# A change to a kernel

A Trainium2 kernel in raw Bass. Each change is traced through the code before it is run; then its result is given, and at the end why.

## The inputs

From the reference program:

~~~python
D_MODEL = 1024
BATCH = 1
SEQ = 512
DEPTH = 2
CHUNK = 64
Q_BLOCK = 128
MEM_LEN = 256
BRANCH_D = D_MODEL // 2
N_BRANCH = 3
CONV_D = BRANCH_D
CONV_K = 31
DIFF_HEADS = 4
DIFF_DH = D_MODEL // 16
DIFF_VD = 2 * DIFF_DH
DIFF_D = DIFF_HEADS * DIFF_VD
GMLP_D = BRANCH_D
GMLP_GROUPS = 4
GMLP_GD = GMLP_D // GMLP_GROUPS
GMLP_CHUNK = 128
N_REL_BUCKETS = 32
REL_MAX_DIST = 128
XATTN_HEADS = 4
XATTN_DH = D_MODEL // 8
XATTN_D = XATTN_HEADS * XATTN_DH
D_FF = 2816
FFN_K = 3
EPS = 1e-6
NEG_INF = -1e30
COL_A = 2 * CONV_D
COL_QK = DIFF_HEADS * 2 * DIFF_DH
COL_V = DIFF_D
COL_C = 2 * GMLP_D
COL_G = N_BRANCH * D_MODEL
IN_COLS = COL_A + 2 * COL_QK + COL_V + COL_C + COL_G
SPLITS = (COL_A, COL_A + COL_QK, COL_A + 2 * COL_QK, COL_A + 2 * COL_QK + COL_V, COL_A + 2 * COL_QK + COL_V + COL_C)
kernel_name = 'hybrid_chunk_causal_encoder'
~~~

The reference program's inputs, by name, type and shape:

~~~text
x: float32 [1, 512, 1024]
mem: float32 [1, 256, 1024]
rel_bias: float32 [32, 4]
norm_mix_g: float32 [2, 1024]
w_in: float32 [2, 1024, 6656]
gate_b: float32 [2, 3, 1024]
conv_w: float32 [2, 31, 512]
conv_b: float32 [2, 512]
conv_ln_g: float32 [2, 512]
conv_ln_b: float32 [2, 512]
lam_q1: float32 [2, 64]
lam_k1: float32 [2, 64]
lam_q2: float32 [2, 64]
lam_k2: float32 [2, 64]
subln_g: float32 [2, 128]
gmlp_ln_g: float32 [2, 512]
gmlp_ln_b: float32 [2, 512]
w_s: float32 [2, 4, 128, 128]
b_s: float32 [2, 4, 128]
w_br: float32 [2, 3, 512, 1024]
w_out: float32 [2, 1024, 1024]
norm_xattn_g: float32 [2, 1024]
norm_mem_g: float32 [2, 1024]
w_xq: float32 [2, 1024, 512]
w_xkv: float32 [2, 1024, 1024]
w_xo: float32 [2, 512, 1024]
norm_ffn_g: float32 [2, 1024]
w_up: float32 [2, 1024, 5632]
ffn_conv_w: float32 [2, 3, 5632]
ffn_conv_b: float32 [2, 5632]
w_down: float32 [2, 2816, 1024]
norm_final_g: float32 [1024]
~~~

## The kernel

This version passes the check below. Parts that the changes do not touch are left out, as marked.

~~~python
import math
from contextlib import ExitStack
import numpy as np
import concourse.bass as bass
from concourse import mybir
F32 = mybir.dt.float32
F32R = mybir.dt.float32r
ALU = mybir.AluOpType
ACT = mybir.ActivationFunctionType
AX = mybir.AxisListType.X
P = 128
D, S, DEPTH, MEM = 1024, 512, 2, 256
KD = D // P
BR = 512
KB = BR // P
TB = S // P
MB = MEM // P
CONV_K = 31
PAD = CONV_K - 1
HEADS = 4
CHUNK = 64
FF = 2816
NF = FF // P
FF_GROUPS = ((0, 2), (2, 4), (6, 4), (10, 4), (14, 4), (18, 4))
UNIT = 2048
EPS = 1e-6
NEG = -1e30
NREL = S + P - 1
# ... lines 29 to 36 left out
NV = _n
def plan():
    seq = []
    u = 0
    def add(kind, arg, new_unit=True):
        nonlocal u
        if new_unit:
            u += 1
        seq.append((u - 1, kind, arg))
# ... lines 46 to 83 left out
    def ups(n):
        nonlocal up
        for _ in range(n):
            add("up", up)
            up += 1
    def down(g):
        for half in range(2):
            add("dn", (g, 4 * half))
            add("dn", (g, 4 * half + 2), False)
# ... lines 93 to 98 left out
ENTRIES = plan()
NU = ENTRIES[-1][0] + 1
NE = len(ENTRIES)
ENTRY_OF = {}
PAIR = []
PREV = []
FIRST_ON = {}
_holder = [None, None, None]
FIXED = {("xq", 0): 0, ("xq", 1): 1, ("xo", 0): 1, ("xo", 2): 2}
for _i, (_u, _kind, _arg) in enumerate(ENTRIES):
    ENTRY_OF[(_kind, _arg)] = _i
    if _kind == "xv":
        PAIR.append(3)
        PREV.append(None)
        continue
    _allowed = (0, 1, 2) if _u < 12 or _u > 27 else (0, 1)
    if (_kind, _arg) in FIXED:
        _allowed = (FIXED[_kind, _arg],)
    _pair = PAIR[-1] if _kind == "g2" else min(_allowed, key=lambda n: -1 if _holder[n] is None else _holder[n])
    PREV.append(None if _kind == "g2" else _holder[_pair])
    if PREV[-1] is None and _kind != "g2":
        FIRST_ON[_i] = _pair
    PAIR.append(_pair)
    _holder[_pair] = _i
LAST_ON = list(_holder)
TOTAL = DEPTH * NU
assert NU % 2 == 0
NORM_AT = (1, 0)
BY_ACT = {"w", "v", "xk", "xv"}
LAST_UP = max(_u for _u, _kind, _ in ENTRIES if _kind == "up")
LATE = (26, 31, 43, NU - 1)
CROSS = (39, 40, 41)
X_SCORES, X_TURNED, X_OUT = ((4, 5), (0, 1), (4, 5), (0, 1)), ((2, 3), (2, 3), (2, 3), (4, 5)), (0, 1, 6, 7)
POOL_TAILS = (*range(12), *range(44, 48), *range(51, NU - 4))
_kinds = {_u: _kind for _u, _kind, _ in ENTRIES}
BEFORE_EVAC = [_u for _u in range(NU) if _u < 32 and _u not in LATE]
AFTER_EVAC = [_u for _u in range(32, NU) if _u not in LATE and _u not in CROSS and _kinds[_u] != "up"]
BRANCH_OF = (2, 0, 1)
CLN = 13
YB_SPLIT = {20: (0, 1), 23: (2,), 26: (3,)}
MEM_SPLIT = {28: (0, 2), 29: (4,), 30: (6,)}
ATT0 = 13
ATT = {}
for _h in range(HEADS):
    ATT.setdefault(ATT0 + 3 * _h, []).append(("A", _h))
    ATT.setdefault(ATT0 + 3 * _h + 1, []).append(("B", _h))
    ATT.setdefault(ATT0 + 3 * _h + 2, []).append(("C", _h))
for _h in range(HEADS):
    ATT.setdefault(ATT0 + 3 * _h + 3, []).insert(0, ("D", _h))
    ATT.setdefault(ATT0 + 3 * _h + 4, []).insert(0, ("E", _h))
SO = [0, 128, 384, 768]
SC_AT = {(0, 0): (4, 384), (0, 1): (6, 0), (0, 2): (4, 0), (0, 3): (4, 0),
         (1, 0): (5, 384), (1, 1): (6, 256), (1, 2): (5, 0), (1, 3): (5, 0)}
TILES_OF = {"A": ((0, 1), (1, 2), (0, 2), (1, 0), (0, 0), (1, 1)), "B": ((0, 3), (1, 3))}
AO = [0, 512, 896, 1152]
AT_AT = [(4, 0), (5, 0), (6, 0), (6, 256)]
C_IN, C_OUT = (0, 1, 4, 5), (2, 3, 0, 6)
CONV_BANK = 6
_taps = [(_i + _n, _t) for _i in (0, 2) for _t in range(CONV_K) for _n in (0, 1)]
CONV_SLOT = {}
# ... lines 159 to 161 left out
def gate_at(pos, j):
    return 2 if (pos, j) == (2, 6) else 0
def gate_place(pos, j):
    return pos * 4 + j // 2
def of_unit(what, g):
    return ("unit", f"{what}{g}")
def tail_by_pool(g):
    return g >= 2 and (g - 2) % NU in POOL_TAILS
class Line:
    def __init__(self, name, sem, eng, counts):
        self.name, self.sem, self.eng, self.counts = name, sem, eng, counts
        self.n, self.part = 0, None
        self.marks = {}
    def begin(self, part):
        self.part = part
    def finish(self):
        self.counts.update(self.marks)
    def key(self, x):
        return x if isinstance(x, tuple) else (self.part, x)
    def done(self, ins, *labels):
        self.n += 1
        ins.then_inc(self.sem, 1)
        for x in labels:
            self.marks[self.key(x)] = (self.name, self.n)
        return ins
    def own(self, independent=0):
        if self.n > independent:
            self.eng.wait_ge(self.sem, self.n - independent)
    def at(self, *labels):
        if "strict" not in self.counts:
            return 1
        who = {self.counts[self.key(x)][0] for x in labels}
        assert len(who) == 1, labels
        return max(self.counts[self.key(x)][1] for x in labels)
    def need(self, sems, *labels):
        top = {}
        for x in labels:
            who, n = self.counts[self.key(x)] if "strict" in self.counts else (self.name, 0)
            top[who] = max(top.get(who, 0), n)
        for who, n in top.items():
            if n:
                self.eng.wait_ge(sems[who], n)
def build(nc, x_t, mem_t, units, pvec, bs, lam, w_st, rel_bias, onehot, ident_in, out, counts):
    ctx = ExitStack()
    with ctx:
        def sb(name, shape, dt=F32):
            return ctx.enter_context(nc.sbuf_tensor(name, shape, dt))
        def sem(name):
            return ctx.enter_context(nc.semaphore(name))
        x_hd = sb("x_hd", [P, KD, S], F32R)
        x_tl = sb("x_tl", [P, KD, S], F32R)
        w_hd = sb("w_hd", [P, 2, UNIT], F32R)
        w_tl = sb("w_tl", [P, 2, UNIT], F32R)
# ... lines 215 to 221 left out
        resid = sb("resid", [P, KD, S])
        q_sb, k_sb = resid[:, 0:4, :], resid[:, 4:8, :]
        cg = sb("cg", [P, KB + 3, PAD + S])
        merged = sb("merged", [P, KD, S])
# ... lines 226 to 231 left out
        sq = sb("sq", [P, 2, S])
        r_all = sq[:, 0, :]
        ssum = sb("ssum", [P, S])
        bias_t = sb("bias_t", [P, 2, S])
        pv_all = sb("pv_all", [P, DEPTH, NV])
        r0 = sb("r0", [P, S])
        wsbs = sb("wsbs", [P, 2, S])
        ident = sb("ident", [P, P])
        ones = sb("ones", [P, P])
# ... lines 241 to 246 left out
        ms, rs, rs0 = sb("ms", [P, 4])[:], sb("rs", [P, 4])[:], sb("rs0", [P, 4])[:]
# ... lines 248 to 261 left out
        ps = ctx.enter_context(nc.psum_tensor("ps", [P, 8, S], F32))
        misc = ps[:, 7, :]
        mem_sums = ps[:, 5, 384:384 + MB]
        strip_dram = nc.dram_tensor("strip_dram", (HEADS, NREL + 1), F32).ap()
        bias_rows = nc.dram_tensor("bias_rows", (HEADS, P * (NREL + 1)), F32).ap()
        bias_tiles = nc.dram_tensor("bias_tiles", (HEADS, P, S), F32).ap()
        wsbs_dram = nc.dram_tensor("wsbs_dram", (DEPTH, 2, P, S), F32).ap()
        resid_dram = nc.dram_tensor("resid_dram", (P, KD, S), F32).ap()
        tensor_done, vector_done = sem("tensor_done"), sem("vector_done")
        scalar_done, gpsimd_done = sem("scalar_done"), sem("gpsimd_done")
        SEMS = {"pe": tensor_done, "dve": vector_done, "act": scalar_done, "pool": gpsimd_done}
# ... lines 273 to 282 left out
        out_sent = sem("out_sent")
        vector_waited, gpsimd_waited = sem("vector_waited"), sem("gpsimd_waited")
        block = ctx.enter_context(nc.Block())
        def col(lay, name, i=0, n=1):
            c = _cols[name] + i
            return pv_all[:, lay, c:c + n]
        def banks(e):
            return 2 * PAIR[e]
        UNIT_KINDS = {}
        for e, (u, kind, arg) in enumerate(ENTRIES):
            UNIT_KINDS.setdefault(u, []).append((e, kind, arg))
        FIRST_OF = {u: es[0][0] for u, es in UNIT_KINDS.items()}
        LAST_OF = {u: [e for e, kind, _ in es if kind != "sv"][-1] for u, es in UNIT_KINDS.items()}
        @block.sync
        def _(sp):
            line = Line("sp", None, sp, counts)
            def load_x(n):
                sp.dma_start(resid[:, 2 * n:2 * n + 2, :], x_t[:, 2 * n:2 * n + 2, :]).then_inc(x_in[n], 16)
            half = UNIT // 2
            load_x(0)
            sp.dma_start(raw[:, 0, 0:half], units[0][:, 0:half]).then_inc(half_in, 16)
            load_x(1)
            sp.dma_start(raw[:, 0, half:UNIT], units[0][:, half:UNIT]).then_inc(weights_in[0], 16)
            load_x(2)
            load_x(3)
            sp.dma_start(raw[:, 1, :], units[1]).then_inc(weights_in[1], 16)
            sp.dma_start(ident[:], ident_in).then_inc(ident_loaded, 16)
            sp.dma_start(v_sb[:, 0:DEPTH, :], w_st).then_inc(ws_in, 16)
            sp.dma_start(v_sb[:, DEPTH:2 * DEPTH, :],
                         bs.rearrange("(o l) c -> o l c", o=1).to_broadcast([P, DEPTH, S])).then_inc(ws_in, 16)
            sp.dma_start(bias_t[:, 0, :].rearrange("p (l c) -> p l c", l=DEPTH),
                         lam.rearrange("(o l) c -> o l c", o=1).to_broadcast([P, DEPTH, 256])).then_inc(lam_in, 16)
            def prepare(g):
                if g == 2:
                    sp.wait_ge(vector_done, line.at((0, "strip_copied")))
                    sp.dma_start(strip_dram, strip).then_inc(strip_out, 16)
                if g == 3:
                    sp.wait_ge(strip_out, 16)
                    sp.dma_start(bias_rows.rearrange("h (p s) -> h p s", p=P),
                                 strip_dram.rearrange("h (o s) -> h o s", o=1).to_broadcast([HEADS, P, NREL + 1])
                                 ).then_inc(rows_out, 16)
                if g == 4:
                    sp.wait_ge(rows_out, 16)
                    for h in range(HEADS):
                        src = bias_rows[h, P - 1:P - 1 + (P - 1) * NREL + NREL].rearrange("(p s) -> p s", s=NREL)[:, 0:S]
                        sp.dma_start(bias_tiles[h], src).then_inc(tiles_out, 16)
                if g == 5:
                    sp.wait_ge(vector_done, line.at((0, f"bs{DEPTH - 1}_3")))
                    for lay in range(DEPTH):
                        sp.dma_start(wsbs_dram[lay, 0], v_sb[:, lay, :]).then_inc(wsbs_out, 16)
                        sp.dma_start(wsbs_dram[lay, 1], v_sb[:, DEPTH + lay, :]).then_inc(wsbs_out, 16)
                if g == 6:
                    sp.wait_ge(tiles_out, 16 * HEADS)
                    for h in range(HEADS):
                        sp.dma_start(bias_tiles[h, 0:CHUNK, S - CHUNK:S], neg_tile[:]).then_inc(masked_out, 16)
            for g in range(2, TOTAL):
                sp.wait_ge(gpsimd_done if tail_by_pool(g - 2) else vector_done, line.at(of_unit("tail", g - 2)))
                sp.dma_start(raw[:, g % 2, :], units[g]).then_inc(weights_in[g % 2], 16)
                prepare(g)
            for n in range(2):
                sp.wait_ge(weights_in[n], 16 * (TOTAL // 2))
            line.begin("end")
            for n in range(4):
                sp.wait_ge(vector_done, line.at(f"fin{2 * n + 1}"))
                sp.dma_start(out[:, 2 * n:2 * n + 2, :], resid[:, 2 * n:2 * n + 2, :]).then_inc(out_sent, 16)
            sp.wait_ge(out_sent, 16 * 4)
        @block.gpsimd
        def _(pool):
            line = Line("pool", gpsimd_done, pool, counts)
            def add_squares(tag, n, width=S):
                for t in range(n):
                    pool.wait_ge(scalar_done, line.at(f"{tag}_sq{t}"))
                    line.own()
                    if t:
                        first = sq[:, 0, 0:width] if t == 1 else ssum[:, 0:width]
                        line.done(pool.tensor_tensor(ssum[:, 0:width], first, sq[:, t % 2, 0:width], ALU.add),
                                  f"{tag}_sum{t}", *((f"{tag}_sum0",) if t == 1 else ()))
            def pool_tail(k):
                g = l * NU + k + 2
                if g >= TOTAL:
                    return
                pool.wait_ge(scalar_done, line.at(of_unit("head", g)))
                pool.wait_ge(tensor_done, line.at(of_unit("over", g - 2)))
                line.own()
                line.done(pool.tensor_tensor(w_tl[:, k % 2, :], raw[:, k % 2, :], w_hd[:, k % 2, :].bitcast(F32),
                                             ALU.subtract), of_unit("tail", g))
            def power(tag, dst, src, n):
                pool.wait_ge(vector_done, line.at(f"{tag}_ms"))
                line.own()
                line.done(pool.tensor_tensor(dst, src, half_neg[:, 0:n], ALU.pow), f"{tag}_rs")
            line.begin(0)
            line.done(pool.memset(half_neg[:], -0.5), "half_neg")
            line.done(pool.memset(ones[:], 1.0), "ones")
            line.done(pool.memset(neg_tile[:], NEG))
            line.done(pool.memset(strip, 0.0), "strip_clear")
            for l in range(DEPTH):
# ... lines 379 to 386 left out
                if l:
                    pool.wait_ge(vector_done, line.at("n0_tail7"))
                    pool.sem_inc(gpsimd_waited, 1)
                    pool.dma_start(resid_dram, resid[:]).then_inc(resid_out, 16)
                for k in POOL_TAILS[:12]:
                    pool_tail(k)
# ... lines 393 to 407 left out
                for h in range(HEADS):
# ... lines 409 to 414 left out
                        pool.wait_ge(vector_done, line.at("ya_tail3"))
                        pool.sem_inc(gpsimd_waited, 1)
                        pool.dma_start(memf, mem_t).then_inc(mem_in, 16)
                    if h == 2:
                        add_squares("mem", KD - 1, MEM)
                power("mem", rs[:, 0:MB], ms[:, 0:MB], MB)
                pool.wait_ge(vector_done, line.at("yb_tail3"))
                pool.sem_inc(gpsimd_waited, 1)
                if l:
                    pool.wait_ge(resid_out, 16 * l)
                pool.dma_start(resid[:], resid_dram if l else x_t).then_inc(resid_in, 16)
                for tag in ("r1", "r2"):
                    add_squares(tag, KD - 1)
                    power(tag, rs, ms, 4)
                for k in POOL_TAILS[12:]:
                    pool_tail(k)
            line.begin("end")
            power("r3", rs, ms, 4)
            line.finish()
        @block.scalar
        def _(act):
            line = Line("act", scalar_done, act, counts)
            onehot_t = tmp[0:32, 2:4, :].rearrange("p a b -> p (a b)")[:, 0:NREL]
            act.dma_start(pv_all[:], pvec).then_inc(pvec_in, 16)
            act.dma_start(onehot_t, onehot).then_inc(onehot_in, 16)
            act.dma_start(rb[:], rel_bias).then_inc(onehot_in, 16)
            line.begin(0)
            def op(out, in_, func=ACT.Copy, labels=(), needs=(), **kw):
                line.need(SEMS, *needs)
                line.own()
                line.done(act.activation(out, in_, func, **kw), *labels)
            def head_of_unit(g):
                act.wait_ge(weights_in[g % 2], 16 * (g // 2 + 1))
                op(w_hd[:, g % 2, :], raw[:, g % 2, :], labels=(of_unit("head", g),))
            def squares(tag, src, tiles, needs=lambda t: (), width=S):
                for t in tiles:
                    after = (f"{tag}_sum{t - 2}",) if t >= 2 else ()
                    op(sq[:, t % 2, 0:width], src(t), ACT.Square, (f"{tag}_sq{t}",), needs(t) + after)
            def first_head(lay, t, *after):
                op(x_hd[:, t, :], resid[:, t, :], ACT.Identity, ((lay, f"n0_head{t}"),), after,
                   scale=col(lay, "g_mix", t))
            def first_square(lay, tag, t, *after):
                op(sq[:, t % 2, :], resid[:, t, :], ACT.Square, ((lay, f"{tag}_sq{t}"),),
                   after + (((lay, f"{tag}_sum{t - 2}"),) if t >= 2 else ()))
            op(junk[:, 0:4], half_neg[:], ACT.Identity, needs=("half_neg",))
            act.wait_ge(pvec_in, 16)
            for t in range(KD):
                act.wait_ge(x_in[t // 2], 16)
                first_head(0, t)
            head_of_unit(1)
            for t in range(KD):
                first_square(0, "n0", t)
            def heads_of_x(tag, scale=1.0, src=None, tiles=range(KD), needs=()):
                for t in tiles:
                    source = tmp[:, t % 4, :] if src is None else src[:, t, :]
                    op(x_hd[:, t, :], source, labels=(f"{tag}_head{t}",), needs=(f"{tag}_src{t}",) + needs, scale=scale)
            def scaled_heads(tag, resid_tag, gains, tiles):
                for t in tiles:
                    op(x_hd[:, t, :], resid[:, t, :], ACT.Identity, (f"{tag}_head{t}",), (f"{resid_tag}_{t}",),
                       scale=col(l, gains, t))
            def next_head(k):
                g = l * NU + k + 2
                if g < TOTAL:
                    act.wait_ge(tensor_done, line.at(of_unit("used", g - 2)))
                    head_of_unit(g)
            def exps(h):
                scale = float(P) ** -0.5
                for qb in range(TB):
                    bank, c = X_SCORES[h][qb // 2], 4 * (h % 2) + qb
                    op(ex[:, h % 2, qb, :], ps[:, bank, MEM * (qb % 2):MEM * (qb % 2) + MEM], ACT.Exp,
                       (f"xexp{h}",), (f"xneg{h}",) + ((f"xT{h - 2}",) if h >= 2 else ()), scale=scale,
                       bias=mneg[:, c:c + 1], accum_out=sm[:, c:c + 1])
            def turned(h):
                b0 = X_TURNED[h][0]
                op(atx[h], ps[:, b0:b0 + 2, :], labels=(f"xat{h}",), needs=(f"xT{h}",))
            def values(i):
                e = ENTRY_OF["xv", i]
                act.wait_ge(tensor_done, line.at(f"e{e}"))
                op(vx[:, :, 256 * i:256 * i + 256], ps[:, 6 + i, :].rearrange("p (m e) -> p m e", m=MB),
                   labels=(f"ev{e}",), needs=("mem_tail7",))
            def cross_heads(h):
                op(y_hd[:, h, :], ps[:, X_OUT[h], :], labels=(f"yx_head{h}",), needs=(f"xpv{h}",))
            for l in range(DEPTH):
                line.begin(l)
                for k in range(NU):
                    for e, kind, arg in UNIT_KINDS[k]:
# ... lines 501 to 503 left out
                        if kind in BY_ACT and kind != "xv" or kind == "sv":
                            act.wait_ge(tensor_done, line.at(f"e{e}"))
                        both = ps[:, b:b + 2, :]
                        if kind == "ab":
# ... lines 508 to 577 left out
                    if k in (23, 24):
                        if k == 23:
                            act.wait_ge(mem_in, l * 16 + 16)
                        squares("mem", lambda t: memf[:, t, :], range(4 * (k - 23), 4 * (k - 23) + 4), width=MEM)
                    for t0 in MEM_SPLIT.get(k, ()):
# ... lines 583 to 591 left out
                    if k == 35:
                        act.wait_ge(tensor_done, line.at(of_unit("over", l * NU + 35)))
                        scaled_heads("n1", "r1", "g_x", range(KD))
                    if k == 39:
# ... lines 596 to 607 left out
                        turned(3)
                        values(1)
                        for h in range(HEADS):
                            cross_heads(h)
                        next_head(k)
                    if k in (42, 43):
                        for t in range(4 * (k - 42), 4 * (k - 42) + 4):
                            scaled_heads("n2", "r2", "g_ffn", (t,))
                            op(sq[:, t % 2, :], resid[:, t, :], ACT.Square, (f"r2_sq{t}",),
                               (f"r2_{t}",) + ((f"r2_sum{t - 2}",) if t >= 2 else ()))
                    if k >= NU - 2:
                        act.wait_ge(tensor_done, line.at(of_unit("over", l * NU + LAST_UP)))
                        for t in range(4 * (k - NU + 2), 4 * (k - NU + 2) + 4):
                            if l + 1 < DEPTH:
                                first_head(l + 1, t, f"r3_5_{t}")
                                first_square(l + 1, "n0", t)
                            else:
                                first_square("end", "r3", t, f"r3_5_{t}")
                    if k in LATE:
                        next_head(k)
                    if k == 2 and l == 0:
                        op(ld[:], ld[:], ACT.Exp, ("lam_exp",), ("lam_dot",))
            line.finish()
        @block.vector
        def _(dve):
            line = Line("dve", vector_done, dve, counts)
            def op(fn, *labels, needs=(), plain=False, independent=0):
                line.need(SEMS, *needs)
                line.own(independent)
                if plain:
                    dve.sem_inc(vector_waited, 1)
                line.done(fn(), *labels)
            def tail_of_unit(g):
                slot = g % 2
                if g < TOTAL:
                    op(lambda: dve.tensor_tensor(w_tl[:, slot, :], raw[:, slot, :], w_hd[:, slot, :].bitcast(F32),
                                                 ALU.subtract), of_unit("tail", g),
                       needs=(of_unit("head", g),) + ((of_unit("over", g - 2),) if g >= 2 else ()))
            def tail(dst, src, head, label, needs, scale=None):
                if scale is None:
                    op(lambda: dve.tensor_tensor(dst, src, head.bitcast(F32), ALU.subtract), label, needs=needs)
                else:
                    op(lambda: dve.scalar_tensor_tensor(dst, src, scale, head.bitcast(F32), ALU.mult, ALU.subtract),
                       label, needs=needs)
            def last_sum(tag, n, width=S):
                op(lambda: dve.tensor_tensor(ssum[:, 0:width], ssum[:, 0:width], sq[:, 1, 0:width], ALU.add),
                   f"{tag}_all", needs=(f"{tag}_sum{n - 2}", f"{tag}_sq{n - 1}"))
            def mean_square(tag, dst, n, width, label=None):
                op(lambda: dve.tensor_scalar(dst[:, 0:n], misc[:, 0:n], 1.0 / width, EPS, ALU.mult, ALU.add),
                   f"{tag}_ms", needs=(f"{tag}s",))
            def first_tail(lay, t):
                op(lambda: dve.scalar_tensor_tensor(x_tl[:, t, :], resid[:, t, :], col(lay, "g_mix", t),
                                                    x_hd[:, t, :].bitcast(F32), ALU.mult, ALU.subtract),
                   (lay, f"n0_tail{t}"), needs=((lay, f"n0_head{t}"),), independent=1)
            def first_sum(lay, tag, t):
                if t:
                    first = sq[:, 0, :] if t == 1 else ssum[:]
                    op(lambda: dve.tensor_tensor(ssum[:], first, sq[:, t % 2, :], ALU.add), (lay, f"{tag}_sum{t}"),
                       *(((lay, f"{tag}_sum0"),) if t == 1 else ()), *(((lay, f"{tag}_all"),) if t == KD - 1 else ()),
                       needs=((lay, f"{tag}_sq{t - 1}"), (lay, f"{tag}_sq{t}")))
            def scaled_tails(tag, gains, tiles):
                for t in tiles:
                    op(lambda: dve.scalar_tensor_tensor(x_tl[:, t, :], resid[:, t, :], col(l, gains, t),
                                                        x_hd[:, t, :].bitcast(F32), ALU.mult, ALU.subtract),
                       f"{tag}_tail{t}", needs=(f"{tag}_head{t}",), independent=1)
# ... lines 673 to 698 left out
            def pcol(name):
                return pv_all[:, :, _cols[name]:_cols[name] + 1].rearrange("p l o -> p (l o)")
            def lambda_dots():
                dve.wait_ge(lam_in, 16)
                lamv = bias_t[:, 0, :].rearrange("p (l m two d) -> p l m two d", l=DEPTH, m=2, two=2)
                prod = bias_t[:, 1, 0:DEPTH * 128].rearrange("p (l m d) -> p l m d", l=DEPTH, m=2)
                op(lambda: dve.tensor_tensor(prod, lamv[:, :, :, 0, :], lamv[:, :, :, 1, :], ALU.mult))
                op(lambda: dve.reduce_sum(ld[:].rearrange("p (l m) -> p l m", l=DEPTH), prod, AX), "lam_dot")
            def lambdas():
                op(lambda: dve.tensor_tensor(pcol("neg_lam"), ldv[:, :, 1], ldv[:, :, 0], ALU.subtract),
                   needs=("lam_exp",))
                op(lambda: dve.tensor_tensor(pcol("neg_lam"), pcol("neg_lam"), pcol("lam_init"), ALU.subtract))
                op(lambda: dve.tensor_tensor(pcol("sub_g"), pcol("sub_g"), pcol("lam_rest"), ALU.mult))
            def spatial_biases():
                dve.wait_ge(ws_in, 32)
                for lay in range(DEPTH):
                    for g in range(4):
                        dst = v_sb[:, DEPTH + lay, P * g:P * g + P]
                        c = _cols["gln_b"] + g
                        op(lambda: dve.scalar_tensor_tensor(dst, ps[:, 6 + lay, P * g:P * g + P], pv_all[:, lay, c:c + 1],
                                                            dst, ALU.mult, ALU.add), f"bs{lay}_{g}",
                           needs=(f"wsum{lay}",), independent=1)
# ... lines 721 to 736 left out
            def combine(h):
                op(lambda: dve.reciprocal(rc[:], sm[:]), needs=(f"expA_{h}", f"expB_{h}"))
                op(lambda: dve.scalar_tensor_tensor(rc[:, 4:8], rc[:, 4:8], col(l, "neg_lam"), sm[:, 0:4], ALU.mult,
                                                    ALU.mult))
                for qb in range(TB):
                    w = P * (qb + 1)
                    s0, s1 = s_sb[:, 0, SO[qb]:SO[qb] + w], s_sb[:, 1, SO[qb]:SO[qb] + w]
                    op(lambda: dve.scalar_tensor_tensor(s0, s1, rc[:, 4 + qb:5 + qb], s0, ALU.mult, ALU.add),
                       f"probs{h}", independent=min(qb, 1))
            def conv_taps(taps):
                for i, t in taps:
                    acc = ps[:, CONV_BANK + i % 2, :]
                    dst = cg[:, C_OUT[i], PAD:] if t == CONV_K - 1 else acc
                    w = col(l, "conv_w", CONV_K * i + t)
                    src = cg[:, C_IN[i], t:t + S]
                    if t == 0:
                        op(lambda: dve.tensor_scalar(dst, src, w, col(l, "conv_b", i), ALU.mult, ALU.add),
                           independent=1)
                    else:
                        op(lambda: dve.scalar_tensor_tensor(dst, src, w, acc, ALU.mult, ALU.add),
                           independent=1)
            def act_tail(arg):
                tail(ring_tl[:, arg % 8, :], ft[:, 4 * (arg % 2) + 2, :], ring_hd[:, arg % 8, :], f"act_tail{arg}",
                     (f"act_head{arg}",), 0.5)
            def attention_first(k):
                for job, h in ATT.get(k, ()):
                    if job == "D":
                        for qb in range(TB):
                            a = slice(P * qb, P * qb + P)
                            op(lambda: dve.tensor_scalar(tmp[:, 2, a], misc[:, a], rc[:, qb:qb + 1], None, ALU.mult),
                               f"o_raw{h}", needs=(f"D{h}",), independent=min(qb, 1))
                    elif job == "E":
                        op(lambda: dve.tensor_scalar(q_sb[:, h, :], misc, col(l, "sub_g"), None, ALU.mult), f"ot{h}",
                           needs=(f"E{h}",))
                    elif job in "AB":
                        scores(job, h)
# ... lines 773 to 785 left out
            def cross_maxima(h):
                b0, c = X_SCORES[h][0], 4 * (h % 2)
                op(lambda: dve.tensor_reduce(mx[:, c:c + 4],
                                             ps[:, b0:b0 + 2, :].rearrange("p b (q k) -> p (b q) k", k=MEM),
                                             AX, ALU.max), needs=(f"xqk{h}",))
                op(lambda: dve.tensor_scalar(mneg[:, c:c + 4], mx[:, c:c + 4], -float(P) ** -0.5, None, ALU.mult),
                   f"xneg{h}", needs=(f"xexp{h - 2}",) if h >= 2 else ())
            def normalise(h):
                c = 4 * (h % 2)
                op(lambda: dve.reciprocal(rc[:, c:c + 4], sm[:, c:c + 4]), needs=(f"xexp{h}",))
                for qb in range(TB):
                    view = ex[:, h % 2, qb, :]
                    op(lambda: dve.tensor_scalar(view, view, rc[:, c + qb:c + qb + 1], None, ALU.mult), f"xprob{h}",
                       independent=min(qb, 1))
            for l in range(DEPTH):
# ... lines 801 to 806 left out
                for k in range(NU):
# ... lines 808 to 817 left out
                    for e, kind, arg in UNIT_KINDS[k]:
# ... lines 819 to 863 left out
                        elif kind == "bb":
                            pos, j = arg
                            for i in range(2):
                                gate = tmp[:, gate_at(pos, j) + i, :]
                                dst = merged[:, j + i, :] if pos == 0 else gate
                                labels = [f"ev{e}"] + ([f"gate_used{gate_place(pos, j)}_{i}"] if pos == 0 else [])
                                op(lambda: dve.scalar_tensor_tensor(dst, gate, 1.0, ps[:, b + i, :],
                                                                    ALU.add, ALU.mult), *labels,
                                   needs=(f"th_g{pos}_{j + i}", f"e{e}"), independent=i)
                            if pos:
                                for i in range(2):
                                    dst = merged[:, j + i, :]
                                    gate = tmp[:, gate_at(pos, j) + i, :]
                                    op(lambda: dve.tensor_tensor(dst, dst, gate, ALU.add),
                                       f"gate_used{gate_place(pos, j)}_{i}", *([f"mg_src{j + i}"] if pos == 2 else []),
                                       independent=1)
                        elif kind == "xq":
                            for i in range(2):
                                op(lambda: dve.tensor_tensor(qx[:, 2 * arg + i, :], ps[:, b + i, :], r_all, ALU.mult),
                                   f"ev{e}", needs=(f"e{e}",), independent=i)
                        elif kind in ("out", "xo", "dn"):
                            if kind == "dn" and arg == (len(FF_GROUPS) - 2, 0):
                                act_tail(NF - 1)
                            if kind == "out":
                                dve.wait_ge(resid_in, l * 16 + 16)
                            j = arg[1] if kind == "dn" else arg
                            tag = {"out": "r1", "xo": "r2"}.get(kind) or f"r3_{arg[0]}"
                            for i in range(2):
                                dst = resid[:, j + i, :]
                                op(lambda: dve.tensor_tensor(dst, dst, ps[:, b + i, :], ALU.add), f"{tag}_{j + i}",
                                   f"ev{e}", needs=(f"e{e}",), independent=i)
                            if kind == "dn" and arg[0] == len(FF_GROUPS) - 1:
                                for t0 in (j - 2, j)[0 if j else 1:2 if j == KD - 2 else 1]:
                                    if l + 1 < DEPTH:
                                        first_tail(l + 1, t0)
                                        first_tail(l + 1, t0 + 1)
                                    nxt, tag = (l + 1, "n0") if l + 1 < DEPTH else ("end", "r3")
                                    first_sum(nxt, tag, t0)
                                    first_sum(nxt, tag, t0 + 1)
                        elif kind == "up":
                            f0 = 4 * (arg % 2)
                            if arg == 0:
                                op(lambda: dve.tensor_copy(r_all, misc), "n2_r", needs=("r2b",))
                            for i in range(2):
                                src = tmp[:, 2 * (arg % 2) + i, :]
                                op(lambda: dve.tensor_tensor(src, ps[:, b + i, :], r_all, ALU.mult),
                                   f"up_src{arg}_{i}", f"ev{e}", needs=(f"e{e}",), independent=i)
                            if arg:
                                act_tail(arg - 1)
                            for sh in (1, 2):
                                for i in range(2):
                                    c = arg + NF * i
                                    src, dst = tmp[:, 2 * (arg % 2) + i, :], ft[:, f0 + i, :]
                                    op(lambda: dve.scalar_tensor_tensor(
                                        dst[:, sh:S], src[:, 0:S - sh], col(l, "ffn_w", 3 * c + 2 - sh), dst[:, sh:S],
                                        ALU.mult, ALU.add), f"conv_f{arg}_{i}", needs=(f"lin{arg}_{i}",),
                                        independent=1)
                            if k not in POOL_TAILS:
                                tail_of_unit(l * NU + k + 2)
# ... lines 923 to 996 left out
                            tail(y_tl[:, h, :], ps[:, X_OUT[h], :], y_hd[:, h, :], f"yx_tail{h}", (f"yx_head{h}",))
                    if k in CROSS:
                        tail_of_unit(l * NU + k + 2)
                    if k in (42, 43):
                        scaled_tails("n2", "g_ffn", range(4 * (k - 42), 4 * (k - 42) + 4))
                    if k == 43:
                        last_sum("r2", KD)
                    if k in LATE:
                        tail_of_unit(l * NU + k + 2)
                    if k == 43:
                        mean_square("r2", ms, 4, D)
                    if l == 0:
                        if k == 2:
                            lambda_dots()
                        if k == 4:
                            lambdas()
            line.begin("end")
            mean_square("r3", ms, 4, D)
            for t in range(KD):
                op(lambda: dve.scalar_tensor_tensor(resid[:, t, :], resid[:, t, :], col(l, "g_fin", t), misc,
                                                    ALU.mult, ALU.mult), f"fin{t}", needs=("r3b",))
            line.finish()
        @block.tensor
        def _(pe):
            line = Line("pe", tensor_done, pe, counts)
            def evacuated_by(e):
                return scalar_done if ENTRIES[e][1] in BY_ACT else vector_done
            def column_sums(tag, after=(), dst=misc, n=4):
                pe.wait_ge(vector_done, line.at(f"{tag}_all", *after))
                for t in range(n):
                    i = pe.matmul(dst[:, t:t + 1], ssum[:, P * t:P * t + P], ones[:, 0:1], start=True, stop=True)
                line.done(i, f"{tag}s")
            def spread(tag, n, src=rs):
                pe.wait_ge(vector_done, line.at(f"{tag}_ms"))
                pe.wait_ge(gpsimd_done, line.at(f"{tag}_rs"))
                for t in range(n):
                    i = pe.matmul(misc[:, P * t:P * t + P], src[:, t:t + 1].to_broadcast([P, P]), ident[:],
                                  start=True, stop=True)
                line.done(i, f"{tag}b")
            line.begin(0)
            pe.wait_ge(gpsimd_done, line.at("ones"))
            for _ in range(16):
                pe.matmul(ps[:, 5, 0:P], ones[:], ones[:], start=True, stop=True)
            pe.wait_ge(onehot_in, 32)
            onehot_t = tmp[0:32, 2:4, :].rearrange("p a b -> p (a b)")
# ... lines 1042 to 1044 left out
            def spatial_sums():
                pe.wait_ge(vector_done, line.at("strip_copied"))
                for lay in range(DEPTH):
                    pe.wait_ge(gpsimd_done, line.at(f"ws_mask{lay}"))
                    line.done(pe.matmul(ps[:, 6 + lay, :], ones[:], v_sb[:, lay, :], start=True, stop=True), f"wsum{lay}")
            def tails_ready(g):
                pe.wait_ge(gpsimd_done if tail_by_pool(g) else vector_done, line.at(of_unit("tail", g)))
            def by_tokens(e, xh, xl, tiles, unit, b, middle=None):
                slot, per = unit % 2, 2
                def place(t):
                    return ps[:, b + t // per, 256 * (t % per):256 * (t % per) + 256]
# ... lines 1056 to 1071 left out
            def product(e, kind, arg, unit, middle=None, middle_at=None):
                slot = unit % 2
                b = banks(e)
                if PREV[e] is not None:
                    pe.wait_ge(evacuated_by(PREV[e]), line.at(f"ev{PREV[e]}"))
                elif e in FIRST_ON and l:
                    last = LAST_ON[FIRST_ON[e]]
                    pe.wait_ge(evacuated_by(last), line.at((l - 1, f"ev{last}")))
                if kind in ("w", "v"):
                    return by_tokens(e, x_hd, x_tl, TB, unit, b)
# ... lines 1082 to 1089 left out
                if kind == "xk":
                    hd, tl, width = m_hd, m_tl, MEM
                    tag = "mem" if arg == 0 else None
                elif kind == "bb":
                    hd, tl, nk = (ya_hd, ya_tl, KB) if BRANCH_OF[arg[0]] == 0 else (y_hd, y_tl, KB)
                    tag = ("yc", "ya", "yb")[arg[0]] if arg[1] == 0 else None
                    base = 0 if arg[1] % 4 == 0 else 1024
                elif kind in ("g1", "g2"):
                    tiles, step = (0,) if kind == "g1" else (1,), 128
                    base = 1024 if kind == "g1" else 0
                elif kind == "xo":
                    hd, tl, nk, step = y_hd, y_tl, KB, 512
                    base = 256 * (arg // 2 % 2)
                    tag = "yx" if arg == 0 else None
                elif kind == "dn":
                    g, j = arg
                    first, nk = FF_GROUPS[g]
                    hd, tl, step = ring_hd, ring_tl, 512
                    base = 256 * (j // 2 % 2)
                    if j == 0:
                        pe.wait_ge(vector_done, line.at(f"act_tail{first + nk - 1}"))
                def block(kc, t):
                    c = base + step * kc + (P * t if len(tiles) == 2 else 0)
                    src = (first + kc) % 8 if kind == "dn" else kc
                    return slice(c, c + P), src, ps[:, b + t, 0:width]
                for kc in range(nk):
                    if middle and kc == middle_at:
                        middle()
                    if tag:
                        pe.wait_ge(vector_done, line.at(f"{tag}_tail{kc}"))
                    if unit == 0 and kc == nk // 2:
                        pe.wait_ge(vector_done, line.at(of_unit("head", 0)))
                    for t in tiles:
                        w, src, dst = block(kc, t)
                        pe.matmul(dst, w_hd[:, slot, w], hd[:, src, :], start=kc == 0, stop=False)
                        i = pe.matmul(dst, w_hd[:, slot, w], tl[:, src, :], start=False, stop=False)
                if e == LAST_OF[unit % NU]:
                    line.done(i, of_unit("used", unit))
                if middle and middle_at is None:
                    middle()
                tails_ready(unit)
                for kc in range(nk):
                    for t in tiles:
                        w, src, dst = block(kc, t)
                        i = pe.matmul(dst, w_tl[:, slot, w], hd[:, src, :], start=False, stop=kc == nk - 1)
                return i
            def spatial(e, pair_arg):
                b = banks(e)
                pe.wait_ge(evacuated_by(PREV[e]), line.at(f"ev{PREV[e]}"))
                pe.wait_ge(scalar_done, line.at("vn"))
                pe.wait_ge(wsbs_in, l * 16 + 16)
                for g in (2 * pair_arg, 2 * pair_arg + 1):
                    for n in range(TB):
                        i = pe.matmul(ps[:, b + g % 2, P * n:P * n + P], vn[:, n, P * g:P * g + P],
                                      wsbs[:, 0, P * g:P * g + P], start=True, stop=True)
                return i
            def attention(job, h):
                if job in "AB":
# ... lines 1148 to 1151 left out
                    else:
                        pe.wait_ge(vector_done, line.at(f"ev{ENTRY_OF['k', 1]}"))
                    for m, qb in TILES_OF[job]:
                        bank, c0 = SC_AT[m, qb]
# ... lines 1156 to 1186 left out
            def qk(h):
                pe.wait_ge(vector_done, line.at(f"ev{ENTRY_OF['xq', h // 2]}"))
                pe.wait_ge(scalar_done, line.at(f"xexp{h - 2}" if h >= 2 else f"ev{ENTRY_OF['xk', 1]}"))
                for qb in range(TB):
                    i = pe.matmul(ps[:, X_SCORES[h][qb // 2], MEM * (qb % 2):MEM * (qb % 2) + MEM],
                                  qx[:, h, P * qb:P * qb + P], kx[:, h, :], start=True, stop=True)
                line.done(i, f"xqk{h}")
            def flip(h):
                pe.wait_ge(vector_done, line.at(f"xprob{h}", f"ev{ENTRY_OF['xq', 1]}"))
                if h in (1, 2):
                    pe.wait_ge(scalar_done, line.at(f"xat{h - 1}"))
                for m in range(MB):
                    for qb in range(TB):
                        i = pe.transpose(ps[:, X_TURNED[h][m], P * qb:P * qb + P], ex[:, h % 2, qb, P * m:P * m + P],
                                         ident[:])
                line.done(i, f"xT{h}")
            def pv(h):
                pe.wait_ge(scalar_done, line.at(f"xat{h}", f"ev{ENTRY_OF['xv', h // 2]}"))
                for m in range(MB):
                    i = pe.matmul(ps[:, X_OUT[h], :], vx[:, m, P * h:P * h + P], atx[h][:, m, :],
                                  start=m == 0, stop=m == MB - 1)
                line.done(i, f"xpv{h}")
            def scores_01():
                qk(0)
                qk(1)
            def scores_23():
                flip(0)
                qk(2)
                qk(3)
                flip(1)
            def flips_23():
                flip(2)
                flip(3)
            def first_sums():
                column_sums("n0", (f"bs{DEPTH - 1}_3",) if l == 0 else ())
            def conv_sums():
                column_sums("c", ("c_cent3",))
            CROSS_WORK = {39: scores_01, 40: scores_23, 41: flips_23}
            for l in range(DEPTH):
                line.begin(l)
                for k in range(NU):
# ... lines 1228 to 1244 left out
                    if k == CLN:
                        pe.wait_ge(vector_done, line.at("csum"))
                        line.done(pe.matmul(misc, ones[:], sq[:, 1, :], start=True, stop=True), "cm")
                    if k == CLN + 2:
                        spread("c", 4)
                    for job, h in ATT.get(k, ()):
                        attention(job, h)
                    if k == 26:
                        pe.wait_ge(scalar_done, line.at("att3"))
                        column_sums("mem", (), mem_sums, MB)
                    if k == 27:
                        pe.wait_ge(vector_done, line.at("ot3"))
                        spread("mem", MB)
                    if k == 36:
                        column_sums("r1", ("mem_tail7",))
                    if k == 37:
                        spread("r1", 4)
                    if k == 41:
                        for h in range(HEADS):
                            pv(h)
                    if k == 44:
                        spread("r2", 4)
            line.begin("end")
            column_sums("r3")
            spread("r3", 4)
            line.finish()
    return counts
def bucket_onehot():
    rel = np.arange(NREL) - (S - 1)
    half, exact, far = 16, 8, 128
    n = np.abs(rel)
    ratio = np.log(np.maximum(n, 1).astype(np.float32) / np.float32(exact)) / np.float32(math.log(far / exact))
    large = np.minimum(exact + (ratio.astype(np.float32) * np.float32(half - exact)).astype(np.int32), half - 1)
    bucket = np.where(rel > 0, half, 0) + np.where(n < exact, n, large)
    return (bucket[None, :] == np.arange(32)[:, None]).astype(np.float32)
def lay_out_units(w):
    def chunks(a):
        return a.reshape(a.shape[0] // P, P, a.shape[1]).transpose(1, 0, 2)
    out = np.zeros((DEPTH * NU + 4, P, UNIT), np.float32)
    offs = np.cumsum([0, 1024, 512, 512, 512, 1024])
    for l in range(DEPTH):
        w_in = chunks(w["w_in"][l])
        a0, q0, k0, v0, c0, g0 = offs
        w_up, w_down = chunks(w["w_up"][l]), chunks(w["w_down"][l])
        for e, (u, kind, arg) in enumerate(ENTRIES):
            dst = out[l * NU + u]
            def put(start, block):
                block = block.reshape(P, -1)
                dst[:, start:start + block.shape[1]] = block
            def two(src, a, b, width=P):
                return np.concatenate([src[:, :, a:a + width], src[:, :, b:b + width]], axis=2)
            if kind == "ab":
# ... lines 1297 to 1325 left out
    def cols(a):
        return a.reshape(-1, P).T
# ... lines 1328 to 1343 left out
def kernel(**inputs):
# ... lines 1345 to 1361 left out
    for last in (False, True):
# ... lines 1363 to 1365 left out
        aps = {n: nc.dram_tensor(n, a.shape, F32, kind="ExternalInput").ap() for n, a in arrays.items()}
        out = nc.dram_tensor("out", (P, KD, S), F32, kind="ExternalOutput").ap()
# ... lines 1368 to 1372 left out
~~~

## The check

Each version is built for the chip and then run in the instruction-level simulator with its race detector on. The run must end, and the outputs must be finite and agree with the reference within bounds. A version can fail by a data race, a semaphore race, a deadlock, NaN or inf, wrong values, a read of memory that it has not written, or a refusal by the build. The simulator fills memory that was never written with NaN and refuses most reads of bytes that still belong to an earlier tile.

## Change 1, to the kernel above

~~~diff
--- before.py
+++ after.py
@@ -126,6 +126,7 @@
 NORM_AT = (1, 0)
 BY_ACT = {"w", "v", "xk", "xv"}
 LAST_UP = max(_u for _u, _kind, _ in ENTRIES if _kind == "up")
+LAST_DOWN = (len(FF_GROUPS) - 1, KD - 2)
 LATE = (26, 31, 43, NU - 1)
 CROSS = (39, 40, 41)
 X_SCORES, X_TURNED, X_OUT = ((4, 5), (0, 1), (4, 5), (0, 1)), ((2, 3), (2, 3), (2, 3), (4, 5)), (0, 1, 6, 7)
@@ -342,10 +343,10 @@
             for n in range(2):
                 sp.wait_ge(weights_in[n], 16 * (TOTAL // 2))
             line.begin("end")
-            for n in range(4):
-                sp.wait_ge(vector_done, line.at(f"fin{2 * n + 1}"))
-                sp.dma_start(out[:, 2 * n:2 * n + 2, :], resid[:, 2 * n:2 * n + 2, :]).then_inc(out_sent, 16)
-            sp.wait_ge(out_sent, 16 * 4)
+            for a, b in ((2, 4), (4, 6), (6, 7)):
+                sp.wait_ge(vector_done, line.at(f"fin{b - 1}"))
+                sp.dma_start(out[:, a:b, :], resid[:, a:b, :]).then_inc(out_sent, 16)
+            sp.wait_ge(out_sent, 16 * 5)
         @block.gpsimd
         def _(pool):
             line = Line("pool", gpsimd_done, pool, counts)
@@ -430,6 +431,9 @@
                     pool_tail(k)
             line.begin("end")
             power("r3", rs, ms, 4)
+            for t in range(2):
+                pool.wait_ge(scalar_done, line.at("r3_copy", f"fin_src{t}"))
+                line.done(pool.tensor_tensor(resid[:, t, :], merged[:, t, :], r0[:], ALU.mult), f"fin{t}")
             line.finish()
         @block.scalar
         def _(act):
@@ -623,10 +627,19 @@
                                 first_square(l + 1, "n0", t)
                             else:
                                 first_square("end", "r3", t, f"r3_5_{t}")
+                        if k == NU - 2 and l + 1 == DEPTH:
+                            for t in range(2):
+                                op(merged[:, t, :], resid[:, t, :], ACT.Identity, (("end", f"fin_src{t}"),), (),
+                                   scale=col(l, "g_fin", t))
                     if k in LATE:
                         next_head(k)
                     if k == 2 and l == 0:
                         op(ld[:], ld[:], ACT.Exp, ("lam_exp",), ("lam_dot",))
+            line.begin("end")
+            op(r0[:], misc, labels=("r3_copy",), needs=("r3b",))
+            for n, (a, b) in enumerate(((0, 2), (7, 8))):
+                act.wait_ge((gpsimd_done, vector_done)[n], line.at(f"fin{b - 1}"))
+                act.dma_start(out[:, a:b, :], resid[:, a:b, :]).then_inc(out_sent, 16)
             line.finish()
         @block.vector
         def _(dve):
@@ -888,11 +901,15 @@
                                 dve.wait_ge(resid_in, l * 16 + 16)
                             j = arg[1] if kind == "dn" else arg
                             tag = {"out": "r1", "xo": "r2"}.get(kind) or f"r3_{arg[0]}"
+                            last = l + 1 == DEPTH and kind == "dn" and arg == LAST_DOWN
+                            if last:
+                                for t in (4, 5):
+                                    first_sum("end", "r3", t)
                             for i in range(2):
                                 dst = resid[:, j + i, :]
                                 op(lambda: dve.tensor_tensor(dst, dst, ps[:, b + i, :], ALU.add), f"{tag}_{j + i}",
-                                   f"ev{e}", needs=(f"e{e}",), independent=i)
-                            if kind == "dn" and arg[0] == len(FF_GROUPS) - 1:
+                                   f"ev{e}", needs=("e_half",) if last and i == 0 else (f"e{e}",), independent=i)
+                            if kind == "dn" and arg[0] == len(FF_GROUPS) - 1 and not last:
                                 for t0 in (j - 2, j)[0 if j else 1:2 if j == KD - 2 else 1]:
                                     if l + 1 < DEPTH:
                                         first_tail(l + 1, t0)
@@ -1012,7 +1029,7 @@
                             lambdas()
             line.begin("end")
             mean_square("r3", ms, 4, D)
-            for t in range(KD):
+            for t in range(2, KD):
                 op(lambda: dve.scalar_tensor_tensor(resid[:, t, :], resid[:, t, :], col(l, "g_fin", t), misc,
                                                     ALU.mult, ALU.mult), f"fin{t}", needs=("r3b",))
             line.finish()
@@ -1112,6 +1129,19 @@
                     c = base + step * kc + (P * t if len(tiles) == 2 else 0)
                     src = (first + kc) % 8 if kind == "dn" else kc
                     return slice(c, c + P), src, ps[:, b + t, 0:width]
+                if unit == TOTAL - 1 and arg == LAST_DOWN:
+                    tails_ready(unit)
+                    for t in tiles:
+                        for kc in range(nk):
+                            w, src, dst = block(kc, t)
+                            pe.matmul(dst, w_hd[:, slot, w], hd[:, src, :], start=kc == 0, stop=False)
+                            pe.matmul(dst, w_hd[:, slot, w], tl[:, src, :], start=False, stop=False)
+                        for kc in range(nk):
+                            w, src, dst = block(kc, t)
+                            i = pe.matmul(dst, w_tl[:, slot, w], hd[:, src, :], start=False, stop=kc == nk - 1)
+                        if t == 0:
+                            line.done(i, "e_half")
+                    return i
                 for kc in range(nk):
                     if middle and kc == middle_at:
                         middle()
@@ -1265,7 +1295,16 @@
                     if k == 44:
                         spread("r2", 4)
             line.begin("end")
-            column_sums("r3")
+            for n, (square, ready) in enumerate(((ssum[:], "r3_sum5"), (sq[:, 0, :], "r3_sq6"), (sq[:, 1, :], "r3_sq7"))):
+                pe.wait_ge(vector_done if n == 0 else scalar_done, line.at(ready))
+                for t in range(4):
+                    i = pe.matmul(misc[:, t:t + 1], square[:, P * t:P * t + P], ones[:, 0:1], start=n + t == 0,
+                                  stop=n == 2, skip_group_check=True)
+                if n == 2:
+                    line.done(i, "r3s")
+                if n:
+                    for _ in range(5):
+                        pe.matmul(ps[:, 0, 0:P], ones[:], ones[:], start=True, stop=True)
             spread("r3", 4)
             line.finish()
     return counts
~~~

### Trace

1. The hunks, in order.
- `LAST_DOWN = (5, 6)`: a constant.
- SP end: stores of `resid` 2:4, 4:6, 6:7; the `out_sent` target becomes 80.
- Pool end: `resid[:, 0:2]` from `merged` and `r0`; labels `fin0`, `fin1`.
- ACT at `k == NU - 2`, last layer: `merged[:, 0:2]` from `resid`; labels `fin_src`.
- ACT end: copies `misc` (bank 7) to `r0`; stores 0:2 and 7:8.
- DVE last down entry: `first_sum` 4 and 5 move ahead, `e_half` is awaited, sums 6 and 7 go.
- DVE end: `fin` runs over 2..7 and reads `misc`.
- PE last entry: tile-major order, label `e_half`.
- PE end: three-part column sums into `misc[:, 0:4]`, filler matmuls into bank 0.

2. Do the stores cover `out` and meet the count? SP sends 2:4, 4:6, 6:7 and ACT sends 0:2, 7:8. That is all eight tiles in five DMAs, and 5 × 16 = 80 equals `16 * 5`, so only the full set meets the wait. SP waits `fin3`, `fin5`, `fin6` on `vector_done`. ACT waits `fin1` on `gpsimd_done` and `fin7` on `vector_done`, each matching its producer. The store of 0:2 waits for Pool count `fin1`, which needs every Pool increment so far, `fin0` included.

3. Does the moved `first_sum` pair form a cycle? `down(5)` gives unit NU-2 the entries j = 0, 2 and unit NU-1 the entries j = 4, 6, taking it as the last call of `plan`, whose tail is left out. The slice on `t0` yields nothing for j=0, t0=0 for j=2, t0=2 for j=4, and formerly 4 and 6 for j=6.
- New DVE order in unit NU-1: r3_5_4, r3_5_5, sum2, sum3, sum4, sum5, r3_5_6, r3_5_7.
- ACT sq4 needs r3_5_4 and sum2; sq5 needs r3_5_5 and sum3. All four precede sum4.
- sq6 needs r3_5_6 and sum4; sq7 needs r3_5_7 and sum5.
The `r3_5_t` strings key to part 1 on both engines, the `r3_sum` labels to "end". No wait points backwards.

4. Is the first add ordered after `first_sum` 5? `independent=i` is 0 for i=0, so `line.own` waits for all earlier DVE work. For i=1 the add touches tile 7 and bank b+1, apart from tile 6.

5. Does `e_half` let DVE read a bank that PE still writes? For t=0 all matmuls go to `ps[:, b]`, and `e_half` rides on the last one. The Trainium skill, "TensorE: Matmul & The Clock Gate", states that matmuls start and end in program order. DVE then reads bank b while PE writes bank b+1, a different bank. Each bank opens with `start=kc == 0` and holds one group. The `PREV` wait and `tails_ready(unit)` both stand ahead of the new branch.

6. Which labels go with the early `return i`? `of_unit("used", TOTAL-1)` is no longer set. Its consumer is `next_head`, which waits only under `g < TOTAL`, and g = TOTAL+1 here. The label `r3_all` is gone too, and its only printed consumer, `column_sums("r3")`, is removed in the same change. `middle` is skipped, and its caller is left out.

7. Are the three-part sums ordered and right? n=0 waits `r3_sum5` (ssum of tiles 0..5), n=1 waits `r3_sq6` in `sq[:, 0]`, n=2 waits `r3_sq7` in `sq[:, 1]`. Nothing writes `ssum` or `sq` afterwards.
- `start` is true only at n=0, t=0: it clears bank 7's bits, and columns 1..3 then overwrite.
- n=1 and n=2 accumulate on set bits.
- The fillers use `start=True` on bank 0 only, leaving bank 7's bits alone.
The Trainium skill, "PSUM — Partial Sum Buffer", lists one `first_mm` with disjoint columns as a working idiom. The total covers all eight tiles.

8. Is bank 7 free at n=0? The last printed DVE read of `misc` is `n2_r`, far ahead of sum5 in the DVE count that PE waits for. Closed by `pe.wait_ge(vector_done ..., "r3_sum5")`.

9. Can the fillers hit bank 0 during an evacuation? They first run after n=1, behind ACT's sq6, which needs r3_5_6, the read of bank b. The later read r3_5_7 is of bank b+1, with b = 2·PAIR, so an odd bank and never 0. Every earlier evacuation by DVE precedes r3_5_6 through `line.own`.

10. Is the `merged` write safe? `op(merged[:, t, :], resid[:, t, :], ...)` has no needs, but follows squares 0..3, which waited for r3_5_0..3, and `line.own()` waits for those. So `resid` 0 and 1 are final. Earlier uses of `merged` that are printed sit in the `bb` units, long before those DVE counts. Any alias of `merged` among the left-out declarations cannot be judged.

11. Is Pool's new product ordered? It waits `scalar_done` at the larger of `r3_copy` and `fin_src{t}`, both ACT labels in part "end". That covers `r0`, `merged` and ACT's reads of `resid` 0:2. DVE's adds to those tiles precede r3_5_3, upstream of the same chain. All three operands are SBUF, legal for GpSimd. The two products write different tiles, so the missing `line.own()` links nothing. The value is resid × g_fin × spread, as before.

12. Who reads bank 7 after `r3b`?
- ACT: `op(r0[:], misc, labels=("r3_copy",), needs=("r3b",))`.
- DVE: `scalar_tensor_tensor(resid[:, t, :], ..., misc, ...)` with `needs=("r3b",)` for t = 2..7.
Both engines are released by the same PE increment. DVE's `fin2` waits for `r3b` and its own earlier work, not for `r3_copy`. ACT's copy waits for `r3b` and its own work, not for any `fin`. No chain through Pool or PE links them either, since Pool's wait on `r3_copy` holds back only Pool. Both read all 128 partitions and all 512 columns of bank 7. The Trainium skill, "PSUM — Partial Sum Buffer", states that two engines on one bank and quadrant at once collide, a ScalarE read against a VectorE read included, with wrong data for the readers. Before the change only DVE read `misc` here. The new copy is an unordered second reader of the same bank.

13. Weighing. Steps 2 to 11 close on printed waits, with the left-out lines of steps 3, 6 and 10 unjudged. Step 12 stays open on every schedule, because no semaphore orders `r3_copy` against `fin2`..`fin7`, and the two start from one increment. The remaining uncertainty is whether the detector counts two reads of one PSUM bank from different engines as a conflict; the check names bank conflicts among data races. The forecast is a PSUM bank conflict on bank 7 at the end of the kernel.

Verdict before the run: it fails with a data race (chance of passing: 30 in 100).

### Result

The version failed with a data race.

~~~text
PsumBankConflict: PSUM bank conflict (core 0): DVE READ(ps) and the earlier Activation READ(ps) both use PSUM bank 7, partitions 0-31, and nothing orders them: the earlier instruction is Activation instruction #815 and engine DVE is only synchronized with Activation instructions through #814.
Prior Instruction I-3627 : ACT Activation wait:S[scalar_done]>=811 out=[dt.float32@r0_set:[[512, 128], [1, 512]]] in=[dt.float32@ps_set+3584:[[4096, 128], [1, 512]], 0, 1, 0] func=ActivationFunctionType.Copy  update:S[scalar_done]++1
Current Instruction I-8085 : DVE TensorScalarPtr wait:S[vector_done]>=1557 out=[dt.float32@resid_set+1024:[[4096, 128], [1, 512]]] in=[dt.float32@resid_set+1024:[[4096, 128], [1, 512]], dt.float32@pv_all_set+770:[[776, 128], [1, 1]], dt.float32@ps_set+3584:[[4096, 128], [1, 512]]] op0=AluOpType.mult reverse0=False op1=AluOpType.mult reverse1=False apply_transpose=False is_tensor_scalar_addr=False is_scalar_tensor_tensor=True is_tensor_tensor_scan=False negate_second_output=False  update:S[vector_done]++1
~~~

## Trying a fix

Step 12 found this fault. Activation #815, `in=ps_set+3584` into `r0_set`, is `r3_copy`; DVE I-8085, writing `resid_set+1024`, is `fin2`; 3584 / 512 is bank 7. DVE stops at #814. A repair must put every `fin` after `r3_copy`.

~~~diff
--- before.py
+++ after.py
@@ -1032,5 +1032,5 @@
             for t in range(2, KD):
                 op(lambda: dve.scalar_tensor_tensor(resid[:, t, :], resid[:, t, :], col(l, "g_fin", t), misc,
-                                                    ALU.mult, ALU.mult), f"fin{t}", needs=("r3b",))
+                                                    ALU.mult, ALU.mult), f"fin{t}", needs=("r3b", "r3_copy"))
             line.finish()
         @block.tensor
~~~

Each `fin` on DVE now waits for the `scalar_done` count of `r3_copy`, so ACT has finished with bank 7 before `fin2` reads it. The label keys to part "end" on both engines. ACT's copy waits only for `r3b` and earlier ACT work, and its wait for `fin7` comes later, so no cycle forms. Pool reads `r0`, not PSUM. The remaining risk is a second fault, such as an alias of `merged` or `r0` in left-out lines. Chance of passing: 88 in 100.

The patched version passed the check.

The run confirms that DVE's wait for `r3_copy` closes the conflict on bank 7; the patched version was not run on a chip. It cures the fault and gives up the overlap of ACT's copy with DVE's first products. "A repair must put every `fin` after `r3_copy`" is false: the copy could follow `fin7`, or DVE could read `misc` while ACT reads another bank. The order in DVE's queue also makes the wait redundant after `fin2`.

## Why change 1 failed

The deciding rule comes from the Trainium skill, "PSUM — Partial Sum Buffer": two engines may not access one bank and quadrant at once, read against read included. Before the change the same `fin` line was safe because DVE alone read `misc` after `r3b`. That page reports a collision error and mostly wrong data for colliding readers.

On a chip the failing version would be at risk of both whenever the two reads overlap.

The trace in hindsight. Two statements are false. Step 13 says that the check names bank conflicts among data races, while the printed check lists a data race and does not mention bank conflicts. Step 5 puts `tails_ready(unit)` ahead of the new branch, while it is the first line inside it, still ahead of its matmuls. Step 12 decided the case and holds. The result settles step 13's doubt: two unordered reads of one bank from different engines count as a conflict. The patched version keeps all the code that steps 2 to 10 cover, and it passed. Step 3 assumed that `down(5)` ends `plan`, step 6 left the skipped `middle` unjudged, and step 10 left aliases of `merged` unjudged; all three rested on left-out lines. Steps 8 and 10 went by printed uses of `misc` and `merged` alone.

To carry over. When work on a PSUM result is split across engines, list every engine that reads that bank after the producing mark. Waiting on the same TensorE increment does not order two readers on different engines. If nothing else orders them, they need separate banks, separate quadrants of one bank, or a wait between them.
